# Pool-layer bias row added through split F32R ones-matmuls instead of fp32 identity matmuls

A Trainium2 kernel in raw Bass, reviewed for correctness before it was run.

## The reference

~~~python
import math
import jax, jax.numpy as jnp
from jax import lax
import numpy as np
D_MODEL = 1024
BATCH = 1
SEQ = 256
DEPTH = 2
HEAD_DIM = 64
A_HEADS = D_MODEL // 256
A_VDIM = 2 * HEAD_DIM
A_QK_WIDTH = A_HEADS * 2 * HEAD_DIM
A_V_WIDTH = A_HEADS * A_VDIM
B_HEADS = D_MODEL // 128
B_WIDTH = B_HEADS * HEAD_DIM
IN_WIDTH = 2 * A_QK_WIDTH + A_V_WIDTH + 3 * B_WIDTH
MIX_WIDTH = A_V_WIDTH + B_WIDTH
D_FF = 2816
GRID_W = 64
NA_ROWS = 8
NA_COLS = 16
POOL_WINDOWS = (2, 4, 8, 16)
POOL_GROUPS = 4
POOL_GROUP_DIM = D_MODEL // POOL_GROUPS
ROPE_THETA = 10000.0
Q_BLOCK = 128
EPS = 1e-6
N_MOD = 9
N_EVEN = (DEPTH + 1) // 2
N_ODD = DEPTH // 2
NEG_INF = -1e30
kernel_name = "hybrid_diffattn_natten_pool_macaron_adaln"
def rmsnorm(x, g):
    xf = x.astype(jnp.float32)
    y = xf * lax.rsqrt(jnp.mean(xf * xf, axis=-1, keepdims=True) + EPS)
    return (y * g.astype(jnp.float32)).astype(x.dtype)
def modulate(h, shift, scale):
    return h * (1 + scale[:, None, :]) + shift[:, None, :]
def swiglu(h, w13, w2):
    a, b = jnp.split(h @ w13, 2, axis=-1)
    return (jax.nn.silu(a) * b) @ w2
def rope(x, pos):
    d = x.shape[-1]
    inv = ROPE_THETA ** (-jnp.arange(0, d, 2, dtype=jnp.float32) / d)
    ang = pos.astype(jnp.float32)[:, None] * inv[None, :]
    cos = jnp.cos(ang).astype(x.dtype)
    sin = jnp.sin(ang).astype(x.dtype)
    x1, x2 = x[..., : d // 2], x[..., d // 2:]
    return jnp.concatenate([x1 * cos - x2 * sin, x1 * sin + x2 * cos], axis=-1)
def diff_attention(q, k, v, qk_norm, lam_params, subln_g, lambda_init):
    B_, S, H, _, d = q.shape
    pos = jnp.arange(S)
    q = rope(rmsnorm(q, qk_norm[0]).transpose(0, 2, 3, 1, 4), pos)
    k = rope(rmsnorm(k, qk_norm[1]).transpose(0, 2, 3, 1, 4), pos)
    v = v.transpose(0, 2, 1, 3)
    lp = lam_params.astype(jnp.float32)
    lam = jnp.exp(jnp.sum(lp[0] * lp[1])) - jnp.exp(jnp.sum(lp[2] * lp[3])) + lambda_init
    scale = d ** -0.5
    nb = S // Q_BLOCK
    qb = q.reshape(B_, H, 2, nb, Q_BLOCK, d).transpose(3, 0, 1, 2, 4, 5)
    def block(qblk):
        s = jnp.einsum('bhmqd,bhmkd->bhmqk', qblk, k).astype(jnp.float32) * scale
        p = jax.nn.softmax(s, axis=-1)
        w = p[:, :, 0] - lam * p[:, :, 1]
        return jnp.einsum('bhqk,bhkv->bhqv', w.astype(v.dtype), v)
    o = lax.map(block, qb)
    o = o.transpose(1, 0, 3, 2, 4).reshape(B_, S, H, 2 * d)
    o = rmsnorm(o, subln_g) * (1.0 - lambda_init)
    return o.reshape(B_, S, H * 2 * d)
def neighbourhood_attention(q, k, v, qk_norm, rpb):
    B_, S, H, d = q.shape
    rows = S // GRID_W
    kr = min(NA_ROWS, rows)
    q = rmsnorm(q, qk_norm[0])
    k = rmsnorm(k, qk_norm[1])
    def to_grid(t):
        return t.reshape(B_, rows, GRID_W, H, d).transpose(1, 0, 3, 2, 4)
    qg, kg, vg = to_grid(q), to_grid(k), to_grid(v)
    col = jnp.arange(GRID_W)
    col_start = jnp.clip(col - NA_COLS // 2, 0, GRID_W - NA_COLS)
    col_in = (col[None, :] >= col_start[:, None]) & (col[None, :] < col_start[:, None] + NA_COLS)
    dc_idx = jnp.clip(col[None, :] - col[:, None] + NA_COLS - 1, 0, 2 * NA_COLS - 2)
    scale = d ** -0.5
    def row_block(args):
        qr, r = args
        rs = jnp.clip(r - kr // 2, 0, rows - kr)
        kb = lax.dynamic_slice_in_dim(kg, rs, kr, axis=0)
        vb = lax.dynamic_slice_in_dim(vg, rs, kr, axis=0)
        s = jnp.einsum('bhqd,rbhkd->bhqrk', qr, kb).astype(jnp.float32) * scale
        dr_idx = rs + jnp.arange(kr) - r + NA_ROWS - 1
        bias = rpb[:, dr_idx][:, :, dc_idx].transpose(0, 2, 1, 3)
        s = s + bias[None].astype(jnp.float32)
        s = jnp.where(col_in[:, None, :], s, NEG_INF)
        p = jax.nn.softmax(s.reshape(B_, H, GRID_W, kr * GRID_W), axis=-1)
        p = p.reshape(B_, H, GRID_W, kr, GRID_W).astype(vb.dtype)
        return jnp.einsum('bhqrk,rbhkd->bhqd', p, vb)
    o = lax.map(row_block, (qg, jnp.arange(rows)))
    return o.transpose(1, 0, 3, 2, 4).reshape(B_, S, H * d)
def even_mixer(h, w_in, w_out, a_qk_norm, a_lambda, a_subln, b_qk_norm, b_rpb, lambda_init):
    B_, S, _ = h.shape
    u = h @ w_in
    qa, ka, va, qb, kb, vb = jnp.split(u, 6, axis=-1)
    oa = diff_attention(qa.reshape(B_, S, A_HEADS, 2, HEAD_DIM),
                        ka.reshape(B_, S, A_HEADS, 2, HEAD_DIM),
                        va.reshape(B_, S, A_HEADS, A_VDIM),
                        a_qk_norm, a_lambda, a_subln, lambda_init)
    ob = neighbourhood_attention(qb.reshape(B_, S, B_HEADS, HEAD_DIM),
                                 kb.reshape(B_, S, B_HEADS, HEAD_DIM),
                                 vb.reshape(B_, S, B_HEADS, HEAD_DIM),
                                 b_qk_norm, b_rpb)
    return jnp.concatenate([oa, ob], axis=-1) @ w_out
def multiscale_pool(h, w_grp, b_grp, scale):
    B_, S, D = h.shape
    hf = h.astype(jnp.float32)
    cs = jnp.concatenate([jnp.zeros((B_, 1, D), jnp.float32), jnp.cumsum(hf, axis=1)], axis=1)
    t = jnp.arange(S)
    outs = []
    for g, w in enumerate(POOL_WINDOWS):
        lo = jnp.clip(t - w // 2, 0, S)
        hi = jnp.clip(t - w // 2 + w, 0, S)
        csg = cs[:, :, g * POOL_GROUP_DIM:(g + 1) * POOL_GROUP_DIM]
        seg = jnp.take(csg, hi, axis=1) - jnp.take(csg, lo, axis=1)
        outs.append(seg / (hi - lo).astype(jnp.float32)[None, :, None])
    pooled = jnp.concatenate(outs, axis=-1)
    y = (pooled - hf).astype(h.dtype).reshape(B_, S, POOL_GROUPS, POOL_GROUP_DIM)
    y = jnp.einsum('bsgi,gio->bsgo', y, w_grp).reshape(B_, S, D) + b_grp
    return y * scale
def setup_inputs(seed: int = 0) -> dict:
    key = jax.random.key(seed)
    ks = jax.random.split(key, 17)
    def nrm(k, shape, s):
        return jax.random.normal(k, shape, jnp.float32) * s
    return {
        "x": nrm(ks[0], (BATCH, SEQ, D_MODEL), 1.0),
        "c": nrm(ks[1], (BATCH, D_MODEL), 1.0),
        "ada_w": nrm(ks[2], (DEPTH, D_MODEL, N_MOD * D_MODEL), 0.02),
        "ada_b": nrm(ks[3], (DEPTH, N_MOD * D_MODEL), 0.02),
        "norm_g": 1.0 + nrm(ks[4], (DEPTH, 3, D_MODEL), 0.02),
        "ff_w13": nrm(ks[5], (DEPTH, 2, D_MODEL, 2 * D_FF), D_MODEL ** -0.5),
        "ff_w2": nrm(ks[6], (DEPTH, 2, D_FF, D_MODEL), D_FF ** -0.5),
        "w_in": nrm(ks[7], (N_EVEN, D_MODEL, IN_WIDTH), D_MODEL ** -0.5),
        "w_out": nrm(ks[8], (N_EVEN, MIX_WIDTH, D_MODEL), MIX_WIDTH ** -0.5),
        "a_qk_norm": 1.0 + nrm(ks[9], (N_EVEN, 2, HEAD_DIM), 0.02),
        "a_lambda": nrm(ks[10], (N_EVEN, 4, HEAD_DIM), 0.1),
        "a_subln": 1.0 + nrm(ks[11], (N_EVEN, A_VDIM), 0.02),
        "b_qk_norm": 1.0 + nrm(ks[12], (N_EVEN, 2, HEAD_DIM), 0.02),
        "b_rpb": nrm(ks[13], (N_EVEN, B_HEADS, 2 * NA_ROWS - 1, 2 * NA_COLS - 1), 0.1),
        "pool_w": nrm(ks[14], (N_ODD, POOL_GROUPS, POOL_GROUP_DIM, POOL_GROUP_DIM), POOL_GROUP_DIM ** -0.5),
        "pool_b": nrm(ks[15], (N_ODD, D_MODEL), 0.02),
        "pool_scale": 1.0 + nrm(ks[16], (N_ODD, D_MODEL), 0.1),
    }
def reference(x, c, ada_w, ada_b, norm_g, ff_w13, ff_w2, w_in, w_out, a_qk_norm, a_lambda,
              a_subln, b_qk_norm, b_rpb, pool_w, pool_b, pool_scale):
    B_, S, D = x.shape
    cond = jax.nn.silu(c)
    for layer in range(DEPTH):
        mod = (cond @ ada_w[layer] + ada_b[layer]).reshape(B_, N_MOD, D)
        sh1, sc1, g1, sh2, sc2, g2, sh3, sc3, g3 = [mod[:, i] for i in range(N_MOD)]
        h = modulate(rmsnorm(x, norm_g[layer, 0]), sh1, sc1)
        x = x + 0.5 * g1[:, None, :] * swiglu(h, ff_w13[layer, 0], ff_w2[layer, 0])
        h = modulate(rmsnorm(x, norm_g[layer, 1]), sh2, sc2)
        if layer % 2 == 0:
            e = layer // 2
            lambda_init = 0.8 - 0.6 * math.exp(-0.3 * layer)
            mix = even_mixer(h, w_in[e], w_out[e], a_qk_norm[e], a_lambda[e], a_subln[e],
                             b_qk_norm[e], b_rpb[e], lambda_init)
        else:
            o = layer // 2
            mix = multiscale_pool(h, pool_w[o], pool_b[o], pool_scale[o])
        x = x + g2[:, None, :] * mix
        h = modulate(rmsnorm(x, norm_g[layer, 2]), sh3, sc3)
        x = x + 0.5 * g3[:, None, :] * swiglu(h, ff_w13[layer, 1], ff_w2[layer, 1])
    return x
_drawn_inputs = setup_inputs
def setup_inputs(seed=0):
    import zlib
    import numpy as np
    out = dict(_drawn_inputs(seed))
    spreads = {}
    factors = {'norm_g': 5.25,
     'a_qk_norm': 8.0,
     'a_lambda': 4.857,
     'a_subln': 35.273,
     'b_qk_norm': 8.0,
     'b_rpb': 25.105,
     'pool_b': 54.131,
     'pool_scale': 3.188}
    for name, (base, spread) in spreads.items():
        noise = np.random.default_rng([zlib.crc32(name.encode()), seed]).standard_normal(out[name].shape)
        drawn = base * np.exp(spread * noise) if base else spread * noise
        out[name] = __import__('jax').numpy.asarray(drawn.astype(out[name].dtype))
    for name, factor in factors.items():
        out[name] = (out[name] * factor).astype(out[name].dtype)
    return out
~~~

## The kernel before

This version passed the check below.

Parts that the change does not touch are left out, as marked.

~~~python
import math
from contextlib import ExitStack
import numpy as np
import concourse.bass as bass
from concourse import mybir
P = 128
D = 1024
SEQ = 256
TT = SEQ // P
KT = D // P
DFF = 2816
NC = DFF // P
NMOD = 9
HD = 64
A_HEADS = 4
B_HEADS = 8
GRID_W = 64
ROWS = SEQ // GRID_W
NA_ROWS, NA_COLS = 8, 16
EPS = 1e-6
NEG = -1e30
LAM0 = 0.8 - 0.6 * math.exp(0.0)
SCALE = HD ** -0.5
WINDOWS = (2, 4, 8, 16)
F32 = mybir.dt.float32
F32R = mybir.dt.float32r
ACT = mybir.ActivationFunctionType
ALU = mybir.AluOpType
AX = mybir.AxisListType
FFN_PAIR = [0, 19, 30, 42]
WIN_PAIR, WOUT_PAIR, POOL_PAIR = 11, 17, 41
ADA_RING = 4
SUB_OF_FFN = [0, 2, 3, 5]
MIX_Y_BANK = (4, 2)
PAIRS = NC // 2
LAST = PAIRS - 1
VECTORS = (0, 1, 2, 3, 4, 6, 7, 5, 8, 9, 10, 15, 16, 11, 13, 12, 14, 17)
ADA_FIRST = [2, 8, 13, 17]
ADA_COUNT = [{2: 3, 3: 4, 4: 5, 5: 5, 6: 5, 7: 6, 8: 6, 9: 6}, {p: 5 for p in range(2, 10)},
             {p: 4 for p in range(2, 10)}, {2: 4, 3: 4}]
ACC_IN_XN = (1, 3, 5, 9, 11, 13, 15)
MOD_BANK = 6
ROW_TILES = (((5, 7), (1, 5, 7)), ((1, 5), (1, 3, 5)))
POOL_SHIFT, POOL_SCALE = 15, 14
ACOL_AT = (2, 4, 6, 8, 11, 10)
HLO = [0, 16, 40, 56, 72, 80]
HLO_MIX = 32
HHI = {0: 0, 1: 16, 2: 32, 3: 48, 5: 64}
HALVED = [(s, t) for s in range(1, 7) for t in range(TT)]
RS_AT = [0, 2, 9, 11, 13, 15]
POOL_BANK = [6, 7, 4, 5]
WIN_COLS = [0, 1, 3, 4, 2, 5]
WIN_SEGS = ("qa", "ka", "qb", "kb", "va", "vb")
PIECES = 2 * (FFN_PAIR[3] + PAIRS)
OWN_SLOTS, SLOTS = 4, 7
MIX_PIECES = range(2 * WIN_PAIR, 2 * FFN_PAIR[1])
POOL_PIECES = range(2 * POOL_PAIR, 2 * POOL_PAIR + 2)
RING_PIECES = range(2 * FFN_PAIR[3], 2 * FFN_PAIR[3] + 2)
BIAS_OVER = 2 * WOUT_PAIR - 1
ARENA_BUSY = [range(0, 4), range(18, 2 * FFN_PAIR[1]), range(76, 2 * FFN_PAIR[3])]
# ... lines 61 to 79 left out
SLOT, BEFORE = plan_slots()
# ... lines 81 to 149 left out
def build_program(nc, x_in, c_col, ada_w, ada_bT, norm_gT, ff_w13, ff_w2, w_in, w_out, a_qk_norm,
# ... lines 151 to 153 left out
    with ctx:
        def sb(name, shape, dt=F32):
            return ctx.enter_context(nc.sbuf_tensor(name, shape, dt))
        def sem(name):
            return ctx.enter_context(nc.semaphore(name))
# ... lines 159 to 196 left out
        acol = sb("acol", [P, 6, KT])
        cond = sb("cond", [P, KT])
        scale_hi, scale_lo = sb("scale_hi", [P, KT], F32R), sb("scale_lo", [P, KT])
        ident = sb("ident", [P, P])
        ones = sb("ones", [P, P])
        ones_r = sb("ones_r", [P, P], F32R)
        exch = sb("exch", [P, P])
        neg_half = sb("neg_half", [P, 32])
        ss = sb("ss", [P, 32])
        e_sq = sb("e_sq", [P, 2, 2 * A_HEADS])
        rstd = sb("rstd", [P, 48])
        q_rstd = rstd[:, 32:48].rearrange("p (t h) -> p h t", t=TT)
        gnorm = sb("gnorm", [P, 2, HD])
        bnorm = sb("bnorm", [P, 2])
        rope = arena[:, 5120:5248].rearrange("p (c t d) -> p c t d", c=2, t=TT)
        lamb = arena[:, 5248:5504].rearrange("p (a d) -> p a d", a=4)
        lo_01 = nc.alloc_sbuf_tensor_at("lo_01", [P, 2, 2048], F32R, offset=arena_at)
        row_r = nc.alloc_sbuf_tensor_at("row_r", [P, D], F32R, offset=arena_at + 4 * 8192)
        lo_2 = nc.alloc_sbuf_tensor_at("lo_2", [P, 2048], F32R, offset=arena_at + 4 * 6144)
        hi2_more = arena_r[:, 1024:3072].rearrange("p (q n) -> p q n", q=2)
        def hi2(Q):
            return (hi2_own, hi2_more)[Q // 2 % 2][:, Q % 2, :]
        def lo2(Q):
            return lo2_all[:, Q % 4, :]
        def u_split(pair):
            return ((u_hi_own, u_lo_own), (arena_r[:, 0:512], arena_r[:, 512:1024]))[pair % 2]
        subln = sb("subln", [P, 1])
        lam = sb("lam", [P, 4])
        nmx = sb("nmx", [P, 16, TT])
        esum = sb("esum", [P, 16, TT])
        erec = sb("erec", [P, 16, TT])
        rope_g = sb("rope_g", [P, 2, TT, 2, HD])
        ps = ctx.enter_context(nc.psum_tensor("ps", [P, 8, 512], F32))
        first_ada = [ada[:, 2 * a:2 * a + 2, :].rearrange("p r (b n) -> p (r b) n", b=2) for a in range(2)]
        first_ada += [raw13[:, 2 + a, :].rearrange("p (j n) -> p j n", j=4) for a in range(2)]
        first_ada += [arena[:, c:c + 2048].rearrange("p (j n) -> p j n", j=4) for c in (0, 2048, 6144, 8192)]
        def acc_of(g):
# ... lines 234 to 261 left out
        gate_bias, gate_ps, gate_ready = sem("gate_bias"), sem("gate_ps"), sem("gate_ready")
        x_tmp, x_done = sem("x_tmp"), sem("x_done")
        ss_done, rstd_tmp, rstd_done, xn_done = sem("ss_done"), sem("rstd_tmp"), sem("rstd_done"), sem("xn_done")
        xT_done, acol_done = sem("xT_done"), sem("acol_done")
        h32_done, hhi_done, hlo_done = sem("h32_done"), sem("hhi_done"), sem("hlo_done")
        ident_in, adab_in = sem("ident_in"), sem("adab_in")
        small_in, x_in_sem, cond_done = sem("small_in"), sem("x_in_sem"), sem("cond_done")
        setup_done, half_set, bias_in, bias_done = sem("setup_done"), sem("half_set"), sem("bias_in"), sem("bias_done")
        lam_done, setup_step = sem("lam_done"), sem("setup_step")
        win_out, seg_ps = sem("win_out"), sem("seg_ps")
        sq_done, qred_done, qk_step, qk_done = sem("sq_done"), sem("qred_done"), sem("qk_step"), sem("qk_done")
        tp_fill, tp_out = sem("tp_fill"), sem("tp_out")
        score_done, max_done, nmx_done, exp_done = sem("score_done"), sem("max_done"), sem("nmx_done"), sem("exp_done")
        biased, window_set = sem("biased"), sem("window_set")
        bnorm_done, mixa_ps, mixa_hi = sem("bnorm_done"), sem("mixa_ps"), sem("mixa_hi")
        esq_done, mixb, mixb_hi = sem("esq_done"), sem("mixb"), sem("mixb_hi")
        erec_done, comb_done, pv_done = sem("erec_done"), sem("comb_done"), sem("pv_done")
        osq_done, omul_done = sem("osq_done"), sem("omul_done")
        pool_in, avg_in, pool_step = sem("pool_in"), sem("avg_in"), sem("pool_step")
        pool_ps, pooled_done, avg_done = sem("pool_ps"), sem("pooled_done"), sem("avg_done")
        row_bias, row_ps, row_ready = sem("row_bias"), sem("row_ps"), sem("row_ready")
        scale_split, gate_hi, gate_lo = sem("scale_split"), sem("gate_hi"), sem("gate_lo")
        h_tmp, h_half, sq_half = sem("h_tmp"), sem("h_half"), sem("sq_half")
        sum_hi, sum_lo = sem("sum_hi"), sem("sum_lo")
        out_sem = sem("out_sem")
        def raw13_count(n):
            return 16 * SLOT[:n + 1].count(SLOT[n])
        w13_v = [ff_w13[f // 2, f % 2].rearrange("(k p) (h n) -> p h k n", p=P, h=2) for f in range(4)]
        w2_v = [ff_w2[f // 2, f % 2].rearrange("(c p) n -> p c n", p=P) for f in range(4)]
        win_v = w_in[0].rearrange("(k p) n -> p k n", p=P)
        wout_v = w_out[0].rearrange("(k p) n -> p k n", p=P)
        pw_v = pool_w[0].rearrange("g (k p) n -> p (g k) n", p=P)
        ada_v = [ada_w[l].rearrange("(j p) n -> p j n", p=P) for l in range(2)]
        out_v = out[0].rearrange("(t p) n -> p t n", p=P)
        x_v = x_in[0].rearrange("(t p) n -> p t n", p=P)
        def unit_src(n):
            size = 1024 if n // 2 == POOL_PAIR else 2048
# ... lines 299 to 318 left out
        def _(sp):
# ... lines 320 to 362 left out
            sp.dma_start(cond[:, :], c_col).then_inc(cond_done, 16)
            sp.dma_start(ident[:, :], identity).then_inc(ident_in, 16)
            def load_first(m):
                half, g, a = m // 4, m // 2 % 2, m % 2
# ... lines 367 to 425 left out
        def _(pool):
            def ada_vector(g, first=0, last=KT):
                layer, v = divmod(VECTORS[g], NMOD)
                for j in range(first, last):
# ... lines 430 to 489 left out
            e_sq2, e_eps = (e_sq[:, i, :].rearrange("p (t h) -> p t h", t=TT) for i in range(2))
            nc.gpsimd.tensor_tensor(e_sq2, e0, e0, ALU.mult).then_inc(esq_done, 1)
            pool.wait_ge(esq_done, 1)
            nc.gpsimd.tensor_scalar(e_sq[:, 1, :], e_sq[:, 0, :], EPS, 0.0, ALU.mult, ALU.add).then_inc(esq_done, 1)
            pool.wait_ge(esq_done, 2)
            pool.wait_ge(osq_done, 2 * A_HEADS)
# ... lines 496 to 509 left out
            for n, src in enumerate((pool_b, pool_scale)):
                if n == 0:
                    pool.wait_ge(x_done, 2 * TT)
                    pool.wait_ge(unit_used, last_in((SLOTS - 1,), POOL_PIECES[0]) + 1)
                pool.dma_start(v_sb[:, n, :], row_bcast(src, D)).then_inc(pool_in, 16)
            pool.wait_ge(unit_used, last_in((SLOTS - 2,), POOL_PIECES[0]) + 1)
            pool.dma_start(avg[:, :, :, :], pool_avg).then_inc(avg_in, 16)
# ... lines 517 to 521 left out
        def _(act):
            def split_hi(n):
# ... lines 524 to 526 left out
                src, (hi, _) = unit_src(n)
                nc.scalar.activation(hi, src, ACT.Copy).then_inc(hi13_done, 1)
            def norm_squares(s, t, part=None):
                c = slice(0, D) if part is None else slice(part * D // 2, (part + 1) * D // 2)
# ... lines 531 to 541 left out
                elif (s, t) == (4, 1):
                    ins.then_inc(sq_half, 1)
            def norm_out(s, t, first=0, last=KT):
                g = NMOD * (s // 3) + 3 * (s % 3)
                if s == 0 and first == 0:
# ... lines 547 to 555 left out
            def gate_copy(k, half, bank):
                act.wait_ge(gate_ps, 2 * k + half + 1)
                dst = pool_gate if k == 4 else gate[:, :]
                nc.scalar.activation(dst[:, half * 512:half * 512 + 512], ps[:, bank, :], ACT.Copy,
                                     scale=1.0 if k in (1, 4) else 0.5).then_inc(gate_ready, 1)
            def row_copy(n, half, bank):
                act.wait_ge(row_ps, 2 * n + half + 1)
                if n == 0:
                    act.wait_ge(unit_used, last_in((OWN_SLOTS,), ARENA_BUSY[2][0]) + 1)
                dst = (shift_row, scale_row)[n]
                nc.scalar.activation(dst[:, half * 512:half * 512 + 512], ps[:, bank, :], ACT.Copy).then_inc(row_ready, 1)
            def scale_diagonals():
                act.wait_ge(acol_done, 5)
                act.wait_ge(xT_done, 16)
                act.wait_ge(row_ps, 2)
                act.wait_ge(scale_split, 2)
                for dst, column in ((xn_r[:, 1, :], scale_hi[:, :].bitcast(F32)), (row_r[:, :], scale_lo[:, :])):
                    for k in range(KT):
                        nc.scalar.activation(dst[:, k * P:(k + 1) * P], ident[:, :], ACT.Copy,
                                             scale=column[:, k:k + 1]).then_inc(row_bias, 1)
            def pool_gate_high():
                act.wait_ge(pool_step, 1)
                act.wait_ge(row_ps, 4)
                nc.scalar.activation(row_r[:, :], acc_of(16), ACT.Copy).then_inc(gate_hi, 1)
            def gate_start(g):
                before = acc_before(g)
                if is_gate(before):
                    act.wait_ge(gate_ps, 2 * gate_of(before) + 2)
                else:
                    act.wait_ge(mod_ps, columns_summed(before))
                if g == 13:
                    act.wait_ge(xT_done, 16)
                for k in range(KT):
                    nc.scalar.activation(acc_of(g)[:, k * P:(k + 1) * P], ident[:, :], ACT.Copy,
                                         scale=adab[:, VECTORS[g], k:k + 1]
                                         ).then_inc(row_bias if g == POOL_SHIFT else gate_bias, 1)
            def sum_high(g):
                act.wait_ge(ada_used, ada_count(g, KT - 1))
                nc.scalar.activation(xn_r[:, 1, :], acc_of(g), ACT.Copy).then_inc(sum_hi, 1)
            def silu(f, p):
                act.wait_ge(unit_used, piece_of(f, p, 1) + 1)
                z = pair_bank(f, p)
                nc.scalar.activation(s_buf[:, :, :], ps[:, z:z + 2, 0:256], ACT.Silu).then_inc(silu_done, 1)
            def u_high(f, p):
                act.wait_ge(uT_done, u_done_count(f, p + 1))
                pair = PAIRS * f + p
                if pair >= 2:
                    act.wait_ge(w2_used, 2 * pair - 2)
                nc.scalar.activation(u_split(pair)[0][:, :], ps[:, pair_bank(f, p), :], ACT.Copy).then_inc(uhi_done, 1)
            def w2_high(Q):
                act.wait_ge(raw2_in[Q % 4], 16 * (Q // 4 + 1))
                nc.scalar.activation(hi2(Q), raw2[:, Q % 4, :], ACT.Copy).then_inc(hi2_done, 1)
            def silu_tile(f, t):
                if t == 0:
# ... lines 610 to 614 left out
            def u_high_tile(f, t):
# ... lines 616 to 618 left out
                nc.scalar.activation(u_hi, ps[:, pair_bank(f, LAST) + t, 0:256].rearrange("p (q n) -> p q n", q=2),
                                     ACT.Copy).then_inc(uhi_done, 1)
            def ffn(f):
                Q0, n0 = NC * f, 2 * FFN_PAIR[f]
# ... lines 623 to 643 left out
                        gate_copy(gate_of(g), 1, spare_bank(f, p) + 1)
                    if row is not None:
                        row_copy(row, 1, spare_bank(f, p) + 1)
                    g = sum_in_pair(f, p + 1)
                    if g is not None and is_split(g):
                        sum_high(g)
                    for g in range(2, len(VECTORS)):
                        if g != 7 and is_row(g) and first_pair(g) == (f, p + 1):
                            gate_start(g)
                    if (f, p) == (2, LAST - 2):
                        scale_diagonals()
                s = SUB_OF_FFN[f] + 1
                silu(f, LAST - 1)
                if f < 3:
                    split_hi(n0 + 2 * PAIRS)
                w2_high(Q0 + NC - 3)
                if f == 2:
                    pool_gate_high()
                u_high(f, LAST - 1)
                w2_high(Q0 + NC - 2)
                silu_tile(f, 0)
                w2_high(Q0 + NC - 1)
                u_high_tile(f, 0)
                if f < 3:
                    split_hi(n0 + 2 * PAIRS + 1)
                    norm_squares(s, 0, 0)
                    norm_squares(s, 0, 1)
                if f == 2:
                    split_hi(RING_PIECES[0])
                silu_tile(f, 1)
                if f < 2:
                    norm_out(s, 0, 0, 4)
                u_high_tile(f, 1)
                if f < 2:
                    norm_out(s, 0, 4, 8)
                if f == 2:
                    split_hi(RING_PIECES[1])
# ... lines 681 to 710 left out
            def win_evac(w, tiles=range(TT)):
                seg = WIN_SEGS[w]
                for t in tiles:
# ... lines 714 to 720 left out
                    else:
                        act.wait_ge(unit_used, 2 * WIN_PAIR + 2 * w + 2)
                    nc.scalar.activation(dst, ps[:, 4 + t, :], ACT.Copy).then_inc(win_out, 1)
            tp = [0]
            def tp_evac(dst, scale=1.0, mirror=False):
                tp[0] += 1
                act.wait_ge(tp_fill, tp[0])
                src = ps[:, (tp[0] - 1) % 2, :]
                if mirror:
                    src, dst = mirrored(src), dst.rearrange("p (g n) -> p g n", n=GRID_W)
                nc.scalar.activation(dst, src, ACT.Copy, scale=scale).then_inc(tp_out, 1)
            def qk_evac(ab, part):
                if ab == 1 and part == 0:
# ... lines 734 to 768 left out
            def a_output(m):
                act.wait_ge(mixa_ps, m + 1)
                nc.scalar.activation(hT_hi[:, 2 * m:2 * m + 2, :].rearrange("p j n -> p (j n)"), ps[:, 6 + m, :],
                                     ACT.Copy, scale=subln[:, 0:1]).then_inc(mixa_hi, 1)
            def b_output(m):
                tp[0] += 1
                act.wait_ge(tp_fill, tp[0])
                nc.scalar.activation(hT_hi[:, 4 + 2 * m:6 + 2 * m, :].rearrange("p j (g n) -> p (j g) n", n=GRID_W),
                                     mirrored(ps[:, (tp[0] - 1) % 2, :]), ACT.Copy).then_inc(mixb_hi, 1)
            n0 = 2 * WIN_PAIR
            split_hi(n0 + 3)
# ... lines 780 to 866 left out
        def _(dve):
            V = nc.vector
# ... lines 869 to 896 left out
            def u_low_tile(f, t):
# ... lines 898 to 900 left out
                V.tensor_tensor(u_lo, ps[:, pair_bank(f, LAST) + t, 0:256].rearrange("p (q n) -> p q n", q=2),
                                u_hi.bitcast(F32), ALU.subtract).then_inc(ulo_done, 1)
            def ada_tile(g, j):
                w = ada_weights(dve, g, j)
                dst = acc_of(g)
                if j == 0:
# ... lines 907 to 914 left out
                    if is_row(g):
                        if g == POOL_SHIFT:
                            dve.wait_ge(row_bias, KT)
                        else:
                            dve.wait_ge(gate_bias, KT * (gate_of(g) + 1))
                        V.scalar_tensor_tensor(dst, w, cond[:, 0:1], dst, ALU.mult, ALU.add).then_inc(ada_used, 1)
                    else:
                        V.tensor_scalar(dst, w, cond[:, 0:1], None, ALU.mult).then_inc(ada_used, 1)
                else:
                    dve.wait_ge(ada_used, ada_count(g, j) - 1)
                    V.scalar_tensor_tensor(dst, w, cond[:, j:j + 1], dst, ALU.mult, ALU.add
                                           ).then_inc(ada_used, 1)
            def first_tile(half, g, j):
                w = first_weights(dve, half, g, j)
                dst = acc_of(g)[:, half * 512:half * 512 + 512]
                if j == sum_tiles(half, g)[0]:
                    V.tensor_scalar(dst, w, cond[:, j:j + 1], None, ALU.mult).then_inc(first_used, 1)
                else:
                    dve.wait_ge(first_used, tiles_summed(half, g, sum_tiles(half, g).index(j)))
                    V.scalar_tensor_tensor(dst, w, cond[:, j:j + 1], dst, ALU.mult, ALU.add).then_inc(first_used, 1)
            def add_row(half, g):
                c = slice(half * 512, half * 512 + 512)
# ... lines 937 to 953 left out
            def sum_low(g):
                dve.wait_ge(sum_hi, splits_before(g) + 1)
                V.tensor_tensor(acc_low(g), acc_of(g), xn_r[:, 1, :].bitcast(F32), ALU.subtract).then_inc(sum_lo, 1)
            def mod_half(g, half, bank):
                n, v = columns_before(g), VECTORS[g]
# ... lines 959 to 988 left out
            def norm_scale(s, t):
                dve.wait_ge(rstd_done, RS_AT[s] + t + 1)
                V.tensor_scalar(xn[:, t, :], x[:, t, :], rstd[:, t:t + 1], None, ALU.mult).then_inc(xn_done, 1)
            def pool_scaled(t, part=None):
                c = slice(0, D) if part is None else slice(part * D // 2, (part + 1) * D // 2)
# ... lines 994 to 997 left out
                dve.wait_ge(row_ready, 4)
                V.tensor_tensor(xn[:, t, c], x[:, t, c], scale_row[:, c], ALU.mult).then_inc(h_tmp, 1)
            def pool_shifted(t, part=None):
                c = slice(0, D) if part is None else slice(part * D // 2, (part + 1) * D // 2)
# ... lines 1002 to 1005 left out
            def pool_scale_bias():
                dve.wait_ge(pool_in, 32)
                dve.wait_ge(ada_used, ada_count(16, KT - 1))
                V.tensor_tensor(acc_of(16), acc_of(16), v_sb[:, 1, :], ALU.mult).then_inc(pool_step, 1)
            def identity_less():
                dve.wait_ge(avg_in, 16)
# ... lines 1012 to 1015 left out
            def split_h(h, hi, lo, n):
                V.tensor_copy(hi, h).then_inc(hhi_done, n)
                hhi_n[0] += n
                dve.wait_ge(hhi_done, hhi_n[0])
                V.tensor_tensor(lo, h, hi.bitcast(F32), ALU.subtract).then_inc(hlo_done, n)
            hhi_n = [0]
            def split_wide(src, j, n=2):
# ... lines 1023 to 1028 left out
            def ffn(f):
# ... lines 1030 to 1065 left out
                    for tile in tiles[4:]:
                        ada_tile(*tile)
                    g = sum_in_pair(f, p + 1)
                    if g is not None and is_split(g):
                        sum_low(g)
                    if f == 0 and p == 7:
                        mixer_setup()
                s, nxt, g = SUB_OF_FFN[f] + 1, n0 + 2 * PAIRS, sum_in_pair(f, LAST)
                u_mul(f, LAST - 1)
                if f < 3:
                    split_lo(nxt)
                w2_low(Q0 + NC - 3)
                if f == 2:
                    pool_scale_bias()
                    make_acol(5)
                    identity_less()
                    dve.wait_ge(gate_hi, 1)
                    V.tensor_tensor(acc_r[:, :], acc_of(16), row_r[:, :].bitcast(F32), ALU.subtract).then_inc(gate_lo, 1)
                u_low(f, LAST - 1)
                w2_low(Q0 + NC - 2)
                u_mul_tile(f, 0)
                w2_low(Q0 + NC - 1)
                u_low_tile(f, 0)
                if f < 2:
                    mod_half(g, 0, spare_bank(f, LAST) + 1)
                if f < 2:
                    make_acol(s)
                residual(s, 0, y0_half, s, part=0)
                residual(s, 0, y0_done, s, part=1)
                if f < 3:
                    split_lo(nxt + 1)
                if f < 2:
                    norm_scale(s, 0)
                elif f == 2:
                    pool_scaled(0)
                    pool_shifted(0)
                u_mul_tile(f, 1)
# ... lines 1103 to 1124 left out
            def mixer_setup():
                dve.wait_ge(rope_in, 32)
                V.tensor_scalar(bnorm[:, 0:1], bnorm[:, 0:1], SCALE, None, ALU.mult).then_inc(bnorm_done, 1)
                V.tensor_scalar(gnorm[:, 0, :], gnorm[:, 0, :], SCALE, None, ALU.mult).then_inc(setup_step, 1)
                dve.wait_ge(setup_step, 1)
                for cs in range(2):
                    for t in range(TT):
                        V.tensor_tensor(rope_g[:, cs, t, :, :].rearrange("p q (h d) -> p (q h) d", d=32),
                                        gnorm[:, :, :].rearrange("p q (h d) -> p (q h) d", d=32),
                                        rope[:, cs, t, :].unsqueeze(1).to_broadcast([P, 4, 32]), ALU.mult
                                        ).then_inc(setup_step, 1)
                V.tensor_scalar(subln[:, 0:1], subln[:, 0:1], 1.0 - LAM0, None, ALU.mult).then_inc(setup_step, 1)
                V.tensor_tensor(lamb[:, 0:4:2, :], lamb[:, 0:4:2, :], lamb[:, 1:4:2, :], ALU.mult).then_inc(setup_step, 1)
                dve.wait_ge(setup_step, 7)
                V.tensor_reduce(lam[:, 0:2], lamb[:, 0:4:2, :], AX.X, ALU.add).then_inc(lam_done, 1)
            V.memset(ones[:, :], 1.0).then_inc(setup_done, 1)
            dve.wait_ge(setup_done, 1)
            V.tensor_copy(ones_r[:, :], ones[:, :]).then_inc(setup_done, 1)
            dve.wait_ge(cond_done, 17)
            for j in sum_tiles(0, 0):
# ... lines 1145 to 1204 left out
            def row_max(h):
                for u in (2 * h, 2 * h + 1):
                    dve.wait_ge(score_done, u + 1)
                    V.tensor_reduce(nmx[:, u, :], ps[:, score_bank(u), :].rearrange("p (t n) -> p t n", t=TT), AX.X,
                                    ALU.max, negate=True).then_inc(max_done, 1)
                dve.wait_ge(max_done, 2 * h + 2)
                dve.wait_ge(rstd_done, RS_AT[1] + 2 + 1)
                both = slice(2 * h, 2 * h + 2)
                V.tensor_tensor(nmx[:, both, :], nmx[:, both, :], q_rstd[:, both, :], ALU.mult).then_inc(nmx_done, 2)
            def biased_max(u):
                v = u - 2 * A_HEADS
# ... lines 1216 to 1220 left out
                dve.wait_ge(biased, v + 1)
                V.tensor_reduce(nmx[:, u, :], e_slot(u), AX.X, ALU.max, negate=True).then_inc(nmx_done, 1)
            def bias_window(t):
                dve.wait_ge(bias_in, 16 * TT * 2 * ROWS)
# ... lines 1225 to 1228 left out
            def combine(h):
# ... lines 1230 to 1232 left out
                V.scalar_tensor_tensor(erec[:, 2 * h, :], esum[:, 2 * h, :], lam[:, 0:1], erec[:, 2 * h + 1, :],
                                       ALU.mult, ALU.mult).then_inc(erec_done, 1)
                dve.wait_ge(erec_done, 2 * h + 2)
                a, b = (2 * h) % 4, (2 * h + 1) % 4
                for t in range(TT):
                    V.scalar_tensor_tensor(e_buf[:, a, t, :], e_buf[:, b, t, :], erec[:, 2 * h, t:t + 1],
                                           e_buf[:, a, t, :], ALU.mult, ALU.add).then_inc(comb_done, 1)
            def lambdas():
                dve.wait_ge(lam_done, 2)
                V.tensor_tensor(lam[:, 0:1], lam[:, 3:4], lam[:, 2:3], ALU.subtract).then_inc(lam_done, 1)
                dve.wait_ge(lam_done, 3)
                V.tensor_scalar(lam[:, 0:1], lam[:, 0:1], -LAM0, None, ALU.add).then_inc(lam_done, 1)
                dve.wait_ge(lam_done, 4)
            def a_scale():
                dve.wait_ge(rstd_done, RS_AT[1] + 2 + 4 + 1)
                for m in range(2):
                    rs = rstd[:, 0:2 * A_HEADS].rearrange("p (t h) -> p t h", t=TT)[:, :, 2 * m:2 * m + 2]
                    V.tensor_tensor(mix[:, :, m * 256:m * 256 + 256].rearrange("p t (h d) -> p t h d", d=P), a_out(m),
                                    rs.unsqueeze(3).to_broadcast([P, TT, 2, P]), ALU.mult).then_inc(omul_done, 1)
            def a_low(m):
                dve.wait_ge(mixa_hi, m + 1)
# ... lines 1254 to 1256 left out
            def b_scale(m):
# ... lines 1258 to 1262 left out
                V.tensor_tensor(mix[:, :, 512 + m * 256:768 + m * 256].rearrange("p t (h d) -> p t h d", d=HD), b_out(m),
                                erec[:, u:u + 4, :].rearrange("p h t -> p t h").unsqueeze(3
                                                                                          ).to_broadcast([P, TT, 4, HD]),
                                ALU.mult).then_inc(mixb, 1)
            def b_low(m):
                dve.wait_ge(mixb_hi, m + 1)
# ... lines 1269 to 1360 left out
        def _(pe):
# ... lines 1362 to 1441 left out
            def u_transpose(f, p, tiles=range(TT)):
                z, last = pair_bank(f, p), p == LAST
                pe.wait_ge(u_done, u_done_count(f, p + 1 + (tiles[0] if last else 0)))
                for t in tiles:
                    for q in range(2):
# ... lines 1447 to 1449 left out
            def w2_halves(f, t, half_done, done):
                Q0 = NC * f + NC - 2
                pe.wait_ge(uhi_done, u_done_count(f, LAST + 1 + t))
                for h in range(2):
# ... lines 1454 to 1465 left out
                    elif not t:
                        ins.then_inc(done, 1)
            def w2(Q, tiles=range(TT), last=False, done=w2_used):
                first = Q % NC == 0
                f, p = Q // NC, Q % NC // 2
# ... lines 1471 to 1515 left out
            def row_half(n, half, bank):
# ... lines 1517 to 1523 left out
                mm(ps[:, bank, :], ones_r[:, :], xn_r[:, 1, c], start=True, stop=False)
                mm(ps[:, bank, :], ones_r[:, :], row_r[:, c], start=False, stop=True).then_inc(row_ps, 1)
            def sum_half(g, half, bank):
                if g == POOL_SHIFT:
# ... lines 1528 to 1580 left out
                u_transpose(f, LAST - 1)
                w13(f, LAST, 1, [0])
                if f < 2:
                    sum_half(g, 0, spare)
                w2(Q0 + NC - 4, tiles=[0], done=None)
                u_transpose(f, LAST, [0])
                w2(Q0 + NC - 3, tiles=[0], done=None)
                w2_halves(f, 0, y0_half, y0_done)
                w13(f, LAST, 0, [1])
                w13(f, LAST, 1, [1])
                if f < 2:
                    sum_half(g, 1, spare)
                if f < 2:
                    norm_transpose(s_out, 0)
                w2(Q0 + NC - 4, tiles=[1])
                u_transpose(f, LAST, [1])
                w2(Q0 + NC - 3, tiles=[1])
                w2_halves(f, 1, y1_half, None)
            def pool_bias(t, first=0, last=4):
                for g in range(first, last):
                    ins = mm(ps[:, 2 * t + g // 2, (g % 2) * 256:(g % 2) * 256 + 256], ident[:, :],
                             v_sb[:, 0, g * 256:(g + 1) * 256], start=t == 0 and g % 2 == 0, stop=t == 1,
                             skip_group_check=True)
                return ins
            def pool_average(kt, first, last):
                for j in range(first, last):
                    t0 = kt * (P - max(WINDOWS) // 2)
                    c0 = (j % 2) * 256
                    ins = mm(ps[:, POOL_BANK[j // 2], c0 + t0:c0 + SEQ], xn[:, kt, j * P:(j + 1) * P],
                             avg[:, j // 2, kt, t0:], start=kt == 0 and j % 2 == 0, stop=kt == 1, skip_group_check=True)
                    if j % 2 and kt:
                        ins.then_inc(pool_ps, 1)
            pe.wait_ge(setup_done, 2)
            pe.wait_ge(ident_in, 16)
            pe.wait_ge(cond_done, 17)
            first_row(0, 0, ROW_TILES[0][0])
            norm_transpose(0, 0)
            norm_transpose(0, 1)
            first_sum(0, 0)
            first_row(0, 1, ROW_TILES[0][1])
            first_sum(0, 1)
# ... lines 1622 to 1628 left out
            ffn(0)
            def proj(n, out_of, tiles=range(TT), hs=None, hi_wait=None, start=False, stop=False, done=True, t0_done=None, between=None):
                pe.wait_ge(lo13_done, n + 1)
                for t, kk in [(t, kk) for t in tiles for kk in range(4)]:
# ... lines 1633 to 1797 left out
            pe.wait_ge(biased, B_HEADS)
            proj(2 * WOUT_PAIR, wout_ps(0), tiles=[0], hs=HLO_MIX, hi_wait=mix_high, start=True, done=False)
            weights_transpose(10)
            weights_transpose(11)
# ... lines 1802 to 1808 left out
            for half in range(2):
                gate_half(7, half, MOD_BANK + half)
            proj(2 * WOUT_PAIR + 1, wout_ps(0), tiles=[0], hs=HLO_MIX, hi_wait=mix_high, stop=True, done=False, t0_done=y0_half)
            proj(2 * WOUT_PAIR + 3, wout_ps(1), tiles=[0], stop=True, done=False, t0_done=y0_done)
            proj(2 * WOUT_PAIR, wout_ps(0), tiles=[1], start=True)
            proj(2 * WOUT_PAIR + 1, wout_ps(0), tiles=[1], stop=True)
            proj(2 * WOUT_PAIR + 2, wout_ps(1), tiles=[1], start=True, between=lambda: norm_transpose(2, 0))
            proj(2 * WOUT_PAIR + 3, wout_ps(1), tiles=[1], stop=True)
            ffn(1)
            sum_read(12)
            ffn(2)
            pe.wait_ge(avg_done, TT)
            pe.wait_ge(xn_done, 2 * 4 + 1)
            pool_average(0, 0, 4)
            pe.wait_ge(pool_step, 1)
            pe.wait_ge(gate_lo, 1)
            for half in range(2):
                c = slice(half * 512, half * 512 + 512)
                mm(ps[:, half, :], ones_r[:, :], row_r[:, c], start=True, stop=False)
                mm(ps[:, half, :], ones_r[:, :], acc_r[:, c], start=False, stop=True).then_inc(gate_ps, 1)
            pool_average(0, 4, 8)
            pe.wait_ge(h_half, 1)
            pool_average(1, 0, 4)
            pe.wait_ge(xn_done, 2 * 4 + 2)
            pool_average(1, 4, 8)
            pe.wait_ge(pool_in, 32)
            for half in range(2):
                pe.wait_ge(gate_ready, 9 + half)
                pool_bias(0, 2 * half, 2 * half + 2)
            pe.wait_ge(lo13_done, 2 * POOL_PAIR + 2)
            pe.wait_ge(x_done, 2 * 4)
            for t in range(TT):
                for g in range(4):
                    n = 2 * POOL_PAIR + g // 2
                    if t == 0:
                        pe.wait_ge(hlo_done, HLO[4] + 2 * g + 2)
                    for kk in range(2):
                        k = 2 * g + kk
                        tok = slice(t * P, (t + 1) * P)
                        c0 = (k % 4) * 256
                        hh, hl = hT_hi[:, k, tok], hT_lo[:, k, tok]
                        wh, wl = (v[:, c0:c0 + 256] for v in unit_src(n)[1])
                        dst = ps[:, 2 * t + g // 2, (g % 2) * 256:(g % 2) * 256 + 256]
                        ins = three(dst, ((hh, wh), (hh, wl), (hl, wh)), t == 1 and k % 4 == 0, t == 0 and kk == 1,
                                    shared=True)
                    if g % 2:
                        if t:
                            ins = pool_bias(1, g - 1, g + 1)
                        ins.then_inc(unit_used if t else y0_done if g == 3 else y0_half, 1)
            norm_transpose(5, 0)
            ffn(3)
def kernel(**inputs):
    import concourse.bacc as bacc
    from concourse.bass_utils import run_bass_kernel_spmd
    a = {k: np.ascontiguousarray(v) for k, v in inputs.items()}
    a["c"] = np.ascontiguousarray(a["c"].reshape(KT, P).T)
    a["ada_b"] = np.ascontiguousarray(a["ada_b"].reshape(2 * NMOD, KT, P).transpose(2, 0, 1))
    a["norm_g"] = np.ascontiguousarray(a["norm_g"].reshape(6, KT, P).transpose(2, 0, 1))
    a["b_qk_norm"] = np.ascontiguousarray(np.tile(a["b_qk_norm"][0].T, (2, 1)))
    inv = np.float32(10000.0) ** (-np.arange(0, HD, 2, dtype=np.float32) / np.float32(HD))
    ang = np.arange(SEQ, dtype=np.float32)[:, None] * inv[None, :]
    table = np.stack([np.cos(ang), np.sin(ang)]).astype(np.float32)
    a["rope_cs"] = np.ascontiguousarray(table.reshape(2, TT, P, HD // 2).transpose(2, 0, 1, 3))
    t = np.arange(SEQ)
    avg = []
    for w in WINDOWS:
# ... lines 1875 to 1885 left out
    for name in order:
        arrays[f"in_{name}"] = a[name]
        args.append(nc.dram_tensor(f"in_{name}", a[name].shape, mybir.dt.from_np(a[name].dtype),
                                   kind="ExternalInput").ap())
    out = nc.dram_tensor("out_dram", (1, SEQ, D), F32, kind="ExternalOutput").ap()
# ... lines 1891 to 1894 left out
~~~

## The change

The pool projection adds `pool_b` to its PSUM result. The change replaces the fp32 matmuls of `ident` against the broadcast bias row with two F32R matmuls per bank of `ones_r` against a high and a low part of `pool_b / P`; summing 128 equal rows restores the bias. ScalarE makes the high part and VectorE the low part near the end of `ffn(2)`. Both parts are laid at fixed arena offsets, so no new SBUF is taken, and two new semaphores carry the ordering to TensorE.

~~~diff
--- before.py
+++ after.py
@@ -211,8 +211,10 @@
         rope = arena[:, 5120:5248].rearrange("p (c t d) -> p c t d", c=2, t=TT)
         lamb = arena[:, 5248:5504].rearrange("p (a d) -> p a d", a=4)
         lo_01 = nc.alloc_sbuf_tensor_at("lo_01", [P, 2, 2048], F32R, offset=arena_at)
         row_r = nc.alloc_sbuf_tensor_at("row_r", [P, D], F32R, offset=arena_at + 4 * 8192)
+        bias_lo = nc.alloc_sbuf_tensor_at("bias_lo", [P, D], F32R, offset=arena_at + 4 * 6144)
+        bias_hi = nc.alloc_sbuf_tensor_at("bias_hi", [P, D], F32R, offset=arena_at + 4 * 7168)
         lo_2 = nc.alloc_sbuf_tensor_at("lo_2", [P, 2048], F32R, offset=arena_at + 4 * 6144)
         hi2_more = arena_r[:, 1024:3072].rearrange("p (q n) -> p q n", q=2)
         def hi2(Q):
             return (hi2_own, hi2_more)[Q // 2 % 2][:, Q % 2, :]
@@ -276,8 +278,9 @@
         bnorm_done, mixa_ps, mixa_hi = sem("bnorm_done"), sem("mixa_ps"), sem("mixa_hi")
         esq_done, mixb, mixb_hi = sem("esq_done"), sem("mixb"), sem("mixb_hi")
         erec_done, comb_done, pv_done = sem("erec_done"), sem("comb_done"), sem("pv_done")
         osq_done, omul_done = sem("osq_done"), sem("omul_done")
+        bias_high, bias_low = sem("bias_high"), sem("bias_low")
         pool_in, avg_in, pool_step = sem("pool_in"), sem("avg_in"), sem("pool_step")
         pool_ps, pooled_done, avg_done = sem("pool_ps"), sem("pooled_done"), sem("avg_done")
         row_bias, row_ps, row_ready = sem("row_bias"), sem("row_ps"), sem("row_ready")
         scale_split, gate_hi, gate_lo = sem("scale_split"), sem("gate_hi"), sem("gate_lo")
@@ -576,8 +579,12 @@
             def pool_gate_high():
                 act.wait_ge(pool_step, 1)
                 act.wait_ge(row_ps, 4)
                 nc.scalar.activation(row_r[:, :], acc_of(16), ACT.Copy).then_inc(gate_hi, 1)
+            def pool_bias_high():
+                act.wait_ge(pool_in, 32)
+                act.wait_ge(pool_step, 1)
+                nc.scalar.activation(bias_hi[:, :], v_sb[:, 0, :], ACT.Copy, scale=1.0 / P).then_inc(bias_high, 1)
             def gate_start(g):
                 before = acc_before(g)
                 if is_gate(before):
                     act.wait_ge(gate_ps, 2 * gate_of(before) + 2)
@@ -658,8 +665,9 @@
                     split_hi(n0 + 2 * PAIRS)
                 w2_high(Q0 + NC - 3)
                 if f == 2:
                     pool_gate_high()
+                    pool_bias_high()
                 u_high(f, LAST - 1)
                 w2_high(Q0 + NC - 2)
                 silu_tile(f, 0)
                 w2_high(Q0 + NC - 1)
@@ -1080,8 +1088,11 @@
                     make_acol(5)
                     identity_less()
                     dve.wait_ge(gate_hi, 1)
                     V.tensor_tensor(acc_r[:, :], acc_of(16), row_r[:, :].bitcast(F32), ALU.subtract).then_inc(gate_lo, 1)
+                    dve.wait_ge(bias_high, 1)
+                    V.scalar_tensor_tensor(bias_lo[:, :], v_sb[:, 0, :], 1.0 / P, v_sb[:, 1, :], ALU.mult, ALU.subtract
+                                           ).then_inc(bias_low, 1)
                 u_low(f, LAST - 1)
                 w2_low(Q0 + NC - 2)
                 u_mul_tile(f, 0)
                 w2_low(Q0 + NC - 1)
@@ -1595,13 +1606,13 @@
                 w2(Q0 + NC - 4, tiles=[1])
                 u_transpose(f, LAST, [1])
                 w2(Q0 + NC - 3, tiles=[1])
                 w2_halves(f, 1, y1_half, None)
-            def pool_bias(t, first=0, last=4):
-                for g in range(first, last):
-                    ins = mm(ps[:, 2 * t + g // 2, (g % 2) * 256:(g % 2) * 256 + 256], ident[:, :],
-                             v_sb[:, 0, g * 256:(g + 1) * 256], start=t == 0 and g % 2 == 0, stop=t == 1,
-                             skip_group_check=True)
+            def pool_bias(t, half):
+                c = slice(half * 512, half * 512 + 512)
+                mm(ps[:, 2 * t + half, :], ones_r[:, :], bias_hi[:, c], start=t == 0, stop=False, skip_group_check=True)
+                ins = mm(ps[:, 2 * t + half, :], ones_r[:, :], bias_lo[:, c], start=False, stop=t == 1,
+                         skip_group_check=True)
                 return ins
             def pool_average(kt, first, last):
                 for j in range(first, last):
                     t0 = kt * (P - max(WINDOWS) // 2)
@@ -1830,12 +1841,12 @@
             pe.wait_ge(h_half, 1)
             pool_average(1, 0, 4)
             pe.wait_ge(xn_done, 2 * 4 + 2)
             pool_average(1, 4, 8)
-            pe.wait_ge(pool_in, 32)
+            pe.wait_ge(bias_low, 1)
             for half in range(2):
                 pe.wait_ge(gate_ready, 9 + half)
-                pool_bias(0, 2 * half, 2 * half + 2)
+                pool_bias(0, half)
             pe.wait_ge(lo13_done, 2 * POOL_PAIR + 2)
             pe.wait_ge(x_done, 2 * 4)
             for t in range(TT):
                 for g in range(4):
@@ -1852,9 +1863,9 @@
                         ins = three(dst, ((hh, wh), (hh, wl), (hl, wh)), t == 1 and k % 4 == 0, t == 0 and kk == 1,
                                     shared=True)
                     if g % 2:
                         if t:
-                            ins = pool_bias(1, g - 1, g + 1)
+                            ins = pool_bias(1, g // 2)
                         ins.then_inc(unit_used if t else y0_done if g == 3 else y0_half, 1)
             norm_transpose(5, 0)
             ffn(3)
 def kernel(**inputs):
~~~

## The check

The check is the build for the chip, then a run in the instruction-level simulator with its race detector on. The run must end, and the outputs must be finite and agree with the reference within bounds. The ways it can end:

A. it passes
B. a data race: two accesses to the same memory (SBUF, PSUM or DRAM) that nothing orders, a PSUM bank conflict among them
C. a semaphore race: a wait that different increments can meet, or an increment or clear that is not ordered with a wait and can change what the wait sees
D. deadlock or hang: instructions wait on each other for ever, whether the build finds the cycle, the simulator stops, or the run times out
E. NaN or inf turns up in an output or on the way
F. wrong values: finite, but they differ from the reference by more than the check allows
G. a read of memory that was never written or still holds another tile's data, or an access out of bounds
H. the build refuses the kernel: no space, an operand or instruction that the hardware rules do not allow, or a check of the builder such as low-precision accumulation
I. the chip stops the program with an error

## The review, before the run

**Low part and aliasing (least trusted).** `bias_lo` is computed as `v_sb[:, 0, :] * (1.0 / P) - v_sb[:, 1, :]`. Read plainly, `v_sb[:, 1, :]` is `pool_scale`, which would give a wrong residue of `bias/128 - scale`. It is right only if `bias_hi` lies on `v_sb[:, 1, :]`. The definition of `v_sb` is not shown, so the evidence is indirect:
- The DMA into `v_sb` waits for `last_in((SLOTS - 1,), POOL_PIECES[0])`, the last use of slot 6.
- `lo_2` sits at word 6144 with 2048 columns, and `v_sb` needs 2 × 1024 columns, exactly that span.
- `bias_lo` at 6144 and `bias_hi` at 7168 are then rows 0 and 1.
- The `pool_step` wait in `pool_bias_high` makes sense only if the copy overwrites the scale row.

With that layout the subtraction reads the rounded high part as fp32 bits. The low part is written in place over row 0, element by element.

**Order on row 1.** The DMA fills it (`pool_in` 32). `pool_scale_bias` reads it and raises `pool_step`. ACT waits for `pool_in` 32 and `pool_step` 1, then overwrites it and raises `bias_high`. DVE waits for `bias_high` 1 before it reads. Closed.

**Order on row 0.** ACT reads it before raising `bias_high`. DVE overwrites it after that wait and raises `bias_low`. PE waits for `bias_low` 1, which also covers ACT's `bias_hi` through DVE. The gate pair uses the same chain: `gate_lo` covers `row_r`.

**Later writers of the span.** The old code needed row 0 until `pool_bias(1, ...)`. `ARENA_BUSY[2]` is pieces 76 to 83, and the final matmul still carries the `unit_used` increment, so a slot reload has the same protection. Row 1 was dead after `pool_scale_bias` and must now live as long. The doubt is `pool_gate`, whose address is hidden: if it were `v_sb[:, 1, :]`, `gate_copy(4, ...)` would replace `bias_hi` in good order and give wrong values. That is unlikely. `pool_gate` must last until the pool residual, beyond the `unit_used` events that free a slot, so a non-slot part of the arena is the natural home.

**Deadlock.** ACT's two waits are already met when `pool_gate_high` has passed: `pool_step` implies `pool_in` 32. DVE raises nothing between `gate_hi` and `bias_high` that ACT needs for that copy. PE waits for `bias_low` long after `ffn(2)`. Each new semaphore has one increment and waits of 1.

**PSUM.** `pool_bias(0, half)` writes all 512 columns of bank `half` with `start=True`, then adds the low part with `start=False`; the products then accumulate. By the Trainium skill's "PSUM — Partial Sum Buffer", a first matmul clears the written bits of the whole bank, and here it also writes all its columns. For t = 1, the products start at `k % 4 == 0`. After g = 1 and g = 3, `pool_bias(1, g // 2)` adds across banks 2 and 3 once each, when both 256-column halves hold data. The `gate_ready` wait of 9 + half still protects reuse of banks 0 and 1.

**Shapes and dtypes.** `ones_r` is 128 × 128 F32R and each moving slice is 512 columns: one bank, the form already used for the gate broadcast. Both new operands are written as F32R. `alloc_sbuf_tensor_at` overlap follows `lo_2`. Both visible callers use the new signature.

**Numerics.** `1.0 / P` is exact, the operation order gives scaled bias minus high part, and 128 equal rows sum back to the bias. The high and low parts together keep close to fp32 accuracy. The bias is about 1 in size.

**Semaphore budget.** Two more are added. The visible list is about 66 and the hardware has 256.

Chances: A 82%, B 4%, C 1%, D 2%, E 1%, F 7%, G 1%, H 2%, I 0%.

Forecast: A

## The result

The version read memory that it had not written, or went out of bounds.

~~~text
RuntimeError: Attempt to read data for sbuf tensor arena (id: 27) accessed memory that's potentially conflicting with
  - bias_hi_59 (line 216, 
~~~

## The repair

A later version passed the same check. Against the failing version:

~~~diff
--- before.py
+++ after.py
@@ -1084,19 +1084,19 @@
                     split_lo(nxt)
                 w2_low(Q0 + NC - 3)
                 if f == 2:
                     pool_scale_bias()
                     make_acol(5)
                     identity_less()
                     dve.wait_ge(gate_hi, 1)
                     V.tensor_tensor(acc_r[:, :], acc_of(16), row_r[:, :].bitcast(F32), ALU.subtract).then_inc(gate_lo, 1)
                     dve.wait_ge(bias_high, 1)
-                    V.scalar_tensor_tensor(bias_lo[:, :], v_sb[:, 0, :], 1.0 / P, v_sb[:, 1, :], ALU.mult, ALU.subtract
+                    V.scalar_tensor_tensor(bias_lo[:, :], v_sb[:, 0, :], 1.0 / P, bias_hi[:, :].bitcast(F32), ALU.mult, ALU.subtract
                                            ).then_inc(bias_low, 1)
                 u_low(f, LAST - 1)
                 w2_low(Q0 + NC - 2)
                 u_mul_tile(f, 0)
                 w2_low(Q0 + NC - 1)
                 u_low_tile(f, 0)
                 if f < 2:
                     mod_half(g, 0, spare_bank(f, LAST) + 1)
                 if f < 2:
~~~

## Why

**The fault.** The change gives the bytes of one arena region two names and reads them through the wrong one. `bias_hi = nc.alloc_sbuf_tensor_at("bias_hi", [P, D], F32R, offset=arena_at + 4 * 7168)` makes a tensor of its own over the arena. `v_sb` has no definition in the printed text. The message names tensor `arena`, and the repair changes only one operand, `v_sb[:, 1, :]`. Together these show that `v_sb` is a view of `arena` and that its row 1 overlaps `bias_hi`.

**The order of events.**
1. A DMA fills row 1 with `pool_scale` through the `arena` name (`pool.dma_start(v_sb[:, n, :], ...)`).
2. VectorE reads row 1 in `pool_scale_bias`, through the same name, and raises `pool_step`. Nothing objects.
3. ScalarE waits for `pool_in` 32 and `pool_step` 1. It then writes the high part through the other name: `nc.scalar.activation(bias_hi[:, :], v_sb[:, 0, :], ACT.Copy, scale=1.0 / P)`. From this point the bytes hold data of `bias_hi`.
4. VectorE waits for `bias_high` 1 and runs `V.scalar_tensor_tensor(bias_lo[:, :], v_sb[:, 0, :], 1.0 / P, v_sb[:, 1, :], ALU.mult, ALU.subtract`. The last input asks for row 1 of `arena`, but the latest write there came through `bias_hi`.

The simulator refuses the read: "Attempt to read data for sbuf tensor arena (id: 27) accessed memory that's potentially conflicting with - bias_hi_59 (line 216,". This is not a race. The wait on `bias_high` orders the read after the write, and the message does not complain of order.

The other input of the same instruction, `v_sb[:, 0, :]`, is also read through `arena`. It is legal because the DMA filled row 0 through `arena` and `bias_lo` is first written by this very instruction. The repaired version keeps that read and passes.

**The repair.** One operand changes: `v_sb[:, 1, :]` becomes `bias_hi[:, :].bitcast(F32)`. The read now goes through the tensor that wrote the bytes, so the simulator has nothing to object to. The bitcast leaves the bits as they are and lets VectorE take the rounded high part as fp32. No semaphore, offset or matmul changes, and the later version passed. The new waits, the new `pool_bias` and the placement of both tensors therefore needed no correction.

**Cure or silence.** If row 1 of `v_sb` begins exactly at word 7168, both forms read the same bytes in the same order. The repair then brings the code into line with the simulator's ownership rule and leaves the arithmetic alone. It also removes the reliance on that coincidence: the new operand is the high part wherever `v_sb` lies.

**Not settled.** The message proves an overlap, not that row 1 starts at 7168. It is cut off after the line number, so other conflicting tensors may have been listed. Whether the failing version's sums would have been right without the refusal was not run.

## On a chip

Probably only the checker objects: the engines work on addresses, and `dve.wait_ge(bias_high, 1)` already orders the read after the write, so the chip would fetch the high part's bits if row 1 of `v_sb` starts at the offset of `bias_hi`. This rests on the code and on that unprinted offset; no chip run is shown.

## The review in hindsight

The review named the right instruction as the least trusted place and inferred the overlap correctly. It wrote "It is right only if `bias_hi` lies on `v_sb[:, 1, :]`" and then "With that layout the subtraction reads the rounded high part as fp32 bits". The step that went wrong was to close the matter there. It assumed that bytes written as `bias_hi` may be read as `v_sb` so long as address and order agree, and it gave G 1%.

The line "`alloc_sbuf_tensor_at` overlap follows `lo_2`" checked that overlapping allocations are accepted, not who may read the bytes afterwards. The same hunk held the counter-example: the VectorE instruction just above reads ScalarE's output as `row_r[:, :].bitcast(F32)`, through the name it was written under. `sum_low` does likewise with `xn_r[:, 1, :].bitcast(F32)`. The change, unlike both, wrote the high part under one name and read it under another.

Its order checks and its PSUM checks stand, since the repaired version passed with those lines unchanged.

## What to carry to other kernels

Where separate tensors are laid over one region at fixed offsets, list for each read the name of the tensor that last wrote those bytes, as well as the address and the semaphore. A correctly ordered read through another overlapping name can still be refused by this simulator, as it was here. Read through the writer's handle and bitcast it if the dtype differs. When a review finds that a line is right only because two names share bytes, that finding is itself the suspicion to pursue.
